# A change to a kernel

A Trainium2 kernel in Tile. Each change is traced through the code before it is run; then its result is given, and at the end why.

## The inputs

From the reference program:

~~~python
D_MODEL = 1024
BATCH = 1
SEQ = 512
DEPTH = 2
GRID_W = 64
CTX_LEN = 256
HEAD_DIM = 64
GROUP_WIDTH = D_MODEL // 4
D_MIX = 4 * GROUP_WIDTH
BLOCK = 128
WINDOW = 128
A_HEADS = GROUP_WIDTH // HEAD_DIM
A_KV = A_HEADS // 2
B_HEADS = GROUP_WIDTH // HEAD_DIM
B_KV = B_HEADS // 2
C_HEADS = GROUP_WIDTH // HEAD_DIM
C_DK = HEAD_DIM
C_DV = HEAD_DIM
C_CHUNK = 128
M_HEADS = GROUP_WIDTH // HEAD_DIM
M_HEADDIM = HEAD_DIM
M_GROUPS = 2
M_DSTATE = 128
M_CONV = 3
M_CHUNK = 128
M_WIDTH = M_HEADS * M_HEADDIM
CONV_CH = M_WIDTH + 2 * M_GROUPS * M_DSTATE
D_FF = 4 * D_MODEL
ROPE_BASE = 10000.0
EPS = 1e-6
SPLIT_SIZES = (
    A_HEADS * HEAD_DIM, A_KV * HEAD_DIM, A_KV * HEAD_DIM,
    B_HEADS * HEAD_DIM, B_KV * HEAD_DIM, B_KV * HEAD_DIM,
    C_HEADS * C_DK, C_HEADS * C_DK, C_HEADS * C_DV, C_HEADS * C_DV,
    4 * C_HEADS,
    M_WIDTH, M_WIDTH, M_GROUPS * M_DSTATE, M_GROUPS * M_DSTATE,
    2 * M_HEADS,
)
N_IN = int(sum(SPLIT_SIZES))
~~~

The reference program's inputs, by name, type and shape:

~~~text
x: float32 [1, 512, 1024]
c: float32 [1, 1024]
ctx: float32 [1, 256, 1024]
c_ctx: float32 [1024]
w_ada: float32 [2, 1024, 6144]
b_ada: float32 [2, 6144]
g_norm1: float32 [2, 1024]
g_norm2: float32 [2, 1024]
w_in: float32 [2, 1024, 3096]
sink_a: float32 [2, 4]
g_q_b: float32 [2, 64]
g_k_b: float32 [2, 64]
b_igate: float32 [2, 2, 4]
b_fgate: float32 [2, 2, 4]
g_mlstm: float32 [2, 256]
conv_w: float32 [2, 3, 768]
conv_b: float32 [2, 768]
a_log: float32 [2, 2, 4]
dt_bias: float32 [2, 2, 4]
d_skip: float32 [2, 4]
g_ssm: float32 [2, 256]
w_out: float32 [2, 1024, 1024]
w_ff1: float32 [2, 1024, 4096]
w_ff2: float32 [2, 4096, 1024]
g_final: float32 [1024]
~~~

## The kernel

This version passes the check below. Parts that the changes do not touch are left out, as marked.

~~~python
from contextlib import ExitStack
import concourse.bass as bass
import concourse.tile as tile
from concourse import mybir
from concourse._compat import with_exitstack
F32 = mybir.dt.float32
F32R = mybir.dt.float32r
I32 = mybir.dt.int32
BF16 = mybir.dt.bfloat16
AF = mybir.ActivationFunctionType
ALU = mybir.AluOpType
AX = mybir.AxisListType
PSUM = bass.MemoryType.PSUM
DRAM = bass.MemoryType.DRAM
P = 128
NL = 512
NX = 256
NT = NX + NL
NJ = NT // P
DEPTH = 2
EPS = 1e-6
BIG = 1e30
LN2 = 0.6931471805599453
C_BADA, C_G1, C_G2, C_CW, C_CB, C_GM, C_GS, C_GB, C_GF = 0, 48, 56, 64, 82, 88, 90, 92, 94
NPC = 102
R_SINK, R_GATE, R_ALOG, R_DSK = 0, 4, 28, 36
NPR = 40
K_ID, K_LE, K_GE, K_HI = 0, 128, 256, 384
NCST = 386
G_CQ, G_CK, G_CO, G_DX, G_DB, G_DC, G_CV, G_AQ, G_ABK, G_BQ, G_ABV = range(11)
FILL_D = ((1.0, 0.75, 0.42, 1.0, 4.6), (0.24, 0.75, 1.15, 0.7, 5.2))
FILL_C = ((0.5, 0.75, 1.0, 2.0), (0.57, 0.75, 1.3, 3.2))
FILL_CB = ((2.3, 0.4, 2.0, 4.0, 2.72), (0.67, 0.34, 1.34, 4.0, 0.94))
FILL_A = ((2.94, 4.67), (5.1, 7.62))
ORDERS = ([0, 1, 2, 3, 4, 5], [1, 0, 5, 4, 3, 2])
@with_exitstack
def tile_hybrid_backbone(ctx, tc, xin, cin, wada, wopen, win0, win, wout, wf1, wf2, pcol, prow, cst, rope, out):
    nc = tc.nc
    V, S, G, TE, SY = nc.vector, nc.scalar, nc.gpsimd, nc.tensor, nc.sync
    sb = ctx.enter_context(tc.tile_pool(name="sb", bufs=1))
    ps = ctx.enter_context(tc.tile_pool(name="ps", bufs=1, space=PSUM))
    dr = ctx.enter_context(tc.tile_pool(name="dr", bufs=1, space=DRAM))
    cnt = [0]
    def T(shape, dt=F32, tag=None, bufs=1, name=None):
        cnt[0] += 1
        nm = f"{name or tag}_{cnt[0]}"
        return sb.tile(list(shape), dt, tag=tag or nm, bufs=bufs, name=nm)
    slots = [0]
    def k6(role, shape, dt=F32, name="k6"):
        return T(shape, dt, f"k6_{slots[0][role]}", 1, name)
    def k3(shape, dt=F32R, name="k3"):
        return T(shape, dt, "k3", 16, name)
    def k4(shape, dt=F32, name="k4"):
        return T(shape, dt, "k4", 4, name)
    def ta(shape, dt=F32, name="ta"):
        return T(shape, dt, "ta", 5, name)
    def tf(shape, dt=F32, name="tf"):
        return T(shape, dt, "tf", 3, name)
    def th_(shape, dt=F32, name="th"):
        return T(shape, dt, "th", 4, name)
    def sm(shape, tag, dt=F32, bufs=1):
        return T(shape, dt, "s_" + tag, bufs, tag)
    def pt(shape, tag, bufs):
        cnt[0] += 1
        return ps.tile(list(shape), F32, tag=tag, bufs=bufs, name=f"{tag}_{cnt[0]}")
    def bulk(shape=(P, 512)):
        return pt(shape, "bulk", 2)
    def mx(shape=(P, 512)):
        return pt(shape, "mx", 2)
    def s2():
        return pt((P, 2, 512), "s2", 2)
    def mm(o, l, r, start=True, stop=True):
        return TE.matmul(o, lhsT=l, rhs=r, start=start, stop=stop)
    def act(o, i, f, bias=None, scale=1.0, accum=None):
        kw = {}
        if bias is not None:
            kw["bias"] = bias
        if accum is not None:
            kw["accum_out"] = accum
        return S.activation(o, i, f, scale=scale, **kw)
    def tt(o, a, b, op):
        return V.tensor_tensor(o, a, b, op)
    def ts(o, a, s1, s2_, op0, op1=None):
        if op1 is None:
            return V.tensor_scalar(o, a, s1, None, op0)
        return V.tensor_scalar(o, a, s1, s2_, op0, op1)
    def stt(o, a, s, b, op0, op1):
        return V.scalar_tensor_tensor(o, a, s, b, op0, op1)
    def bc(ap, shape, axis=-1):
        return ap.unsqueeze(len(ap.shape) if axis == -1 else axis).to_broadcast(list(shape))
    cs = T((P, NCST), name="cst")
    cc = sm((P, 8, 2), "cc")
# ... lines 93 to 96 left out
    def load_row(l):
        SY.dma_start(prs[l], prow[l:l + 1, :].to_broadcast([P, NPR]))
    for q in range(4):
        SY.dma_start(xr[q], xin[:, 2 * q:2 * q + 2, :])
# ... lines 101 to 103 left out
    SY.dma_start(pcs[0], pcol[0])
    ident = cs[:, K_ID:K_ID + P]
    ones = T((P, 1), name="ones")
    G.memset(ones, 1.0)
    onesb = T((P, 1), BF16, name="onesb")
    G.memset(onesb, 1.0)
    zer = T((P, 1), name="zer")
    G.memset(zer, 0.0)
# ... lines 112 to 121 left out
    stt(sil, sth, 1.0, sil, ALU.add, ALU.mult)
    V.tensor_copy(idb, ident)
    ts(mkp, cs[:, K_LE:K_LE + P], BIG, -BIG, ALU.mult, ALU.add)
    ts(mkn, cs[:, K_GE:K_GE + P], BIG, -BIG, ALU.mult, ALU.add)
    last_dma = [None]
    def wload(srcs):
        res = []
        for src in srcs:
            _, nk, n = src.shape
            per = 4 if n <= P else 2
            step = per if n <= 256 else 1
            for k in range(0, nk, per):
                h = T((P, per, n), F32R, "wh", 6)
                lo = T((P, per, n), F32R, "wl", 6)
                for q in range(0, per, step):
                    raw = T((P, step, n), F32, "wraw", 4)
                    last_dma[0] = SY.dma_start(raw, src[:, k + q:k + q + step, :]).ins
                    hv, lv = h[:, q:q + step], lo[:, q:q + step]
                    act(hv, raw, AF.Copy)
                    tt(lv, raw, hv.bitcast(F32), ALU.subtract)
                res += [(h[:, q, :], lo[:, q, :]) for q in range(per)]
        return res
    def rsq(out_, src, scale, eps):
        n = src.shape[1]
        v = sm((P, 24), "rv")[:, 0:n]
        y = sm((P, 24), "ry")[:, 0:n]
        w = sm((P, 24), "rw")[:, 0:n]
        ts(v, src, scale, eps, ALU.mult, ALU.add)
        ts(y.bitcast(I32), v.bitcast(I32), -0.5, float(0x5F3759DF), ALU.mult, ALU.add)
        tt(w, y, y, ALU.mult)
        tt(w, w, v, ALU.mult)
        stt(w, w, -10.0 / 3.0, w, ALU.add, ALU.mult)
        stt(y, w, 5.0, y, ALU.add, ALU.mult)
        tt(w, y, y, ALU.mult)
        stt(w, w, -0.5 * 0.375 ** 3, v, ALU.mult, ALU.mult)
        stt(out_, w, 1.5 * 0.375, y, ALU.add, ALU.mult)
    LAT = slice(NX, NT)
    CTX = slice(0, NX)
    MAPS = (tuple(range(12)), (7, 1, 5, 3, 9, 2, 6, 10, 8, 4, 0, 11))
    XOUT_ROLES = (3, 4, 0, 11)
    slots[0] = MAPS[0]
    raw_roles = [0, 1, 2, 4, 5, 6, 7, 8]
    def ada_rows(o, k, w):
        for g in range(4):
            i, m = g % 2, g // 2
            mm(o[32 * g:32 * g + 32, :], silw[:, 2 * (k + i):2 * (k + i) + 32], w[:, i, m * P:(m + 1) * P], k == 0, k == 6)
    def ada_cols(l, cb, row, oc):
        TE.transpose(oc, row, ident)
        r = sm((P, 2, 2), "adr", bufs=2)
        V.tensor_reduce(r, oc.rearrange("p (m g i v) -> p v m g i", m=2, g=2, v=2)[:, :, :, :, 0], AX.X, ALU.add)
        tt(mods[l][:, :, 2 * cb:2 * cb + 2], r,
           pcs[l][:, C_BADA + 2 * cb:C_BADA + 2 * cb + 2].unsqueeze(1).to_broadcast([P, 2, 2]), ALU.add)
    def ada_load(i, cb):
        raws = []
        for kh in range(2):
            raws.append(k6(raw_roles[(2 * i + kh) % 8], (P, 4, 256), name="adaw"))
            SY.dma_start(raws[kh], wada[0, cb, kh])
        return raws
    def ada_first(raws, cb):
        pt_ = mx((P, 256))
        o, oc = pt_[:, 0:P], pt_[:, P:256]
        for kh in range(2):
            for k in range(0, 4, 2):
                ada_rows(o, 4 * kh + k, raws[kh][:, k:k + 2, :])
        row = T((P, P), F32, "adrow", 2)
        act(row, o, AF.Copy)
        ada_cols(0, cb, row, oc)
    ada0 = {"i": 8, "raws": None, "pend": None}
    def ada0_load():
        cb = ada0["i"]
        if cb < 24 and ada0["raws"] is None:
            ada0["raws"] = [T((P, 2, 256), F32, "ada", 4) for _ in range(4)]
            for q in range(4):
                SY.dma_start(ada0["raws"][q], wada[0, cb, q // 2][:, 2 * (q % 2):2 * (q % 2) + 2, :])
    def ada0_finish():
        if ada0["pend"] is not None:
            cb, row = ada0["pend"]
            ada_cols(0, cb, row, bulk((P, P)))
            ada0["pend"] = None
    def ada0_step():
        ada0_finish()
        cb = ada0["i"]
        if cb >= 24:
            return
        o = bulk((P, P))
        for q in range(4):
            ada_rows(o, 2 * q, ada0["raws"][q])
        row = T((P, P), F32, "adrow", 2)
        act(row, o, AF.Copy)
        ada0.update(i=cb + 1, raws=None, pend=(cb, row))
    ada_state = {"i": 0, "pend": None}
    def ada_finish():
# ... lines 214 to 219 left out
        for v in range(nv):
            for m in range(2):
                for t, part in enumerate(parts[v]):
                    mm(ap_[:, v, m:m + 1], part[:, m * P:(m + 1) * P], ones if nv == 2 else onesb, t == 0, t == len(parts[v]) - 1)
        for v in range(nv):
            tt(mods[1][:, v, 2 * cb:2 * cb + 2], ap_[:, v, :], pcs[1][:, C_BADA + 2 * cb:C_BADA + 2 * cb + 2], ALU.add)
    def ada_step():
# ... lines 227 to 231 left out
        with tc.high_priority(offset=-1000000):
            acc = k4((P, nv, 2, 256), name="acc")
            for q in range(4):
                w = ta((P, 2, 256), name="adar")
                SY.dma_start(w, wada[1, cb, q // 2][:, 2 * (q % 2):2 * (q % 2) + 2, :])
                for v in range(nv):
                    dst = acc[:, v] if q == 0 else ta((P, 2, 256), name="adap")
                    for r in range(2):
                        act(dst[:, r, :], w[:, r, :], AF.Copy, scale=sil[:, 2 * q + r, v:v + 1])
# ... lines 241 to 254 left out
    def feat(W, m, acts, sl, tile=bulk):
        o = tile((P, sl.stop - sl.start))
        ms = slice(m * P, (m + 1) * P)
        n = len(W)
        for k in range(n):
            h, lo = W[k]
            ah, al = acts[k]
            mm(o, h[:, ms], ah[:, sl], k == 0, False)
            mm(o, h[:, ms], al[:, sl], False, False)
            mm(o, lo[:, ms], ah[:, sl], False, k == n - 1)
        return o
    def tok_group(W, j, acts, n):
        o = bulk((P, n))
        js = slice(j * P, (j + 1) * P)
        for k in range(8):
            h, lo = W[k]
            ah, al = acts[k]
            mm(o, ah[:, js], h, k == 0, False)
            mm(o, ah[:, js], lo, False, False)
            mm(o, al[:, js], h, False, k == 7)
        return o
    def split_act(src, h, lo, sl):
        act(h[:, sl], src, AF.Copy)
        tt(lo[:, sl], src, h[:, sl].bitcast(F32), ALU.subtract)
    class Rms:
        def __init__(self, n, group=8, eng=V, tile=tf, late=False):
            self.n, self.nj, self.i, self.group, self.eng, self.tile, self.late = n, n // P, 0, group, eng, tile, late
            self.col, self.parts = None, []
        def add(self, x):
            q = self.tile((P, self.n), name="sq")
            act(q, x, AF.Square)
            if self.i % self.group == 0:
                self.part = q
            else:
                self.eng.tensor_tensor(self.part, self.part, q, ALU.add)
            self.i += 1
            if self.i % self.group == 0 or self.i == 8:
                self.parts.append(self.part)
                if not self.late:
                    self.sums()
        def sums(self):
            for part in self.parts:
                first, last = self.col is None, self.i == 8 and part is self.parts[-1]
                if first:
                    self.col = mx((P, self.nj))
                for i in range(self.nj):
                    mm(self.col[:, i:i + 1], part[:, i * P:(i + 1) * P], ones, first and i == 0, last and i == self.nj - 1)
            self.parts = []
        def row(self):
            self.sums()
            r = sm((P, 4), "rc", bufs=2)[:, 0:self.nj]
            rsq(r, self.col, 1.0 / 1024.0, EPS)
            row = mx((P, self.n))
            for i in range(self.nj):
                mm(row[:, i * P:(i + 1) * P], r[:, i:i + 1].to_broadcast([P, P]), ident)
            return row
    def norm_scale(l, v, g0, sc0, cs_=slice(0, 8)):
        s = sm((P, 8), "sc", bufs=4)
        stt(s[:, cs_], mods[l][:, v, sc0 + cs_.start:sc0 + cs_.stop], 1.0, pcs[l][:, g0 + cs_.start:g0 + cs_.stop], ALU.add, ALU.mult)
        return s
    def norm_chunk(xv, sl, s, sh, row, h, lo, pool=False):
        t = ta((P, sl.stop - sl.start), name="xn")
        stt(t, xv, s, row, ALU.mult, ALU.mult)
        if pool:
            act(t, t, AF.Identity, bias=sh)
            act(h[:, sl], t, AF.Copy)
            G.tensor_tensor(lo[:, sl], t, h[:, sl].bitcast(F32), ALU.subtract)
            return
        act(h[:, sl], t, AF.Identity, bias=sh)
        stt(lo[:, sl], t, sh, h[:, sl].bitcast(F32), ALU.add, ALU.subtract)
    class Stream:
        def __init__(self):
            self.gen, self.credit, self.total = None, 0.0, 0.0
        def start(self, granules, total):
            assert self.gen is None
            self.gen, self.credit, self.total, self.gate = self._run(granules), 0.0, total, None
        def _run(self, granules):
            nxt = granules[0][0]()
            for i, (_, groups, *gate) in enumerate(granules):
                W = nxt
                if i + 1 < len(granules):
                    nxt = granules[i + 1][0]()
                if gate:
                    yield gate[0]
                for g in groups:
                    yield from g(W)
        def fill(self, t):
            self.credit += t
            self.total -= t
            while self.credit > 0 and self.gen is not None:
                if self.gate is not None and not self.gate():
                    return
                self.gate = None
# ... lines 348 to 358 left out
        def flush(self):
            self.fill(1e9)
            assert self.gen is None
# ... lines 362 to 364 left out
    def g_feat(m, acts, sl, evac):
        def run(W):
# ... lines 367 to 370 left out
            for k in range(len(W)):
                if todo is not None and k == len(W) // 2:
                    todo()
                h, lo = W[k]
# ... lines 375 to 390 left out
                mm(o, ah[:, js], h, k == 0, False)
                mm(o, ah[:, js], lo, False, False)
                mm(o, al[:, js], h, False, k == 7)
                if k < 7:
                    yield n / 800.0
            evac(o)
            yield n / 800.0
        return run
    def g_do(f, t=0.05):
        def run(W):
            f()
            yield t
        return run
    xspill = dr.tile([P, 8, NL], F32, name="xspill")
    def new_h():
        return [(k3((P, NT), name="h"), k3((P, NT), name="hl")) for _ in range(8)]
    def norm1(st, sl, v):
        row = st.row()
        s = norm_scale(1, v, C_G1, 8)
        for c in range(8):
            norm_chunk(xr[c // 2][:, c % 2, sl], sl, s[:, c:c + 1], mods[1][:, v, c:c + 1], row, *hs[c], pool=c % 2 == 0)
    def norm_out(st, sl, last):
        row = st.row()
        r = T((P, 2, 256), F32, "ada", 4, "fr")[:, 0, :]
        act(r, row, AF.Copy)
        for q in range(4):
            t = ta((P, 2, 256), name="fin")
            for m in range(2):
                if last and (q, m) not in ((1, 1), (2, 1), (3, 1)):
                    tt(t[:, m, :], xr[q][:, m, sl], row, ALU.mult)
                else:
                    G.tensor_tensor(t[:, m, :], xr[q][:, m, sl], r, ALU.mult)
            SY.dma_start(out[:, 2 * q:2 * q + 2, sl.start - NX:sl.stop - NX], t)
    nst = {}
    for l in range(DEPTH):
        slots[0] = MAPS[l]
        need = l < DEPTH - 1
        pc_, pr_, md = pcs[l], prs[l], mods[l]
        first_tok = [2, 3, 4, 5, 0, 1]
        out_tok = first_tok if need else list(range(2, 6))
        segs_out = [LAT, CTX] if need else [LAT]
        def snake(segs):
            return [(0, sl) for sl in segs] + [(1, sl) for sl in segs[::-1]]
        if l == 0:
            raws0 = [ada_load(i, (4, 0)[i]) for i in range(2)]
            W0 = wload([wopen[i, 0] for i in range(2)])
            col = mx((P, NJ))
            for q in range(4):
                sq = [k3((P, NT), F32, name="sq") for _ in range(2)]
                for i in range(2):
                    act(sq[i], xr[q][:, i, :], AF.Square)
                for sl in (LAT, CTX):
                    tt(sq[0][:, sl], sq[0][:, sl], sq[1][:, sl], ALU.add)
                    for j in range(sl.start // P, sl.stop // P):
                        mm(col[:, j:j + 1], sq[0][:, j * P:(j + 1) * P], ones, q == 0 and j == 2, q == 3 and j == 1)
            rj = sm((P, NJ), "rj")
            rsq(rj, col, 1.0 / 1024.0, EPS)
            prow_ = s2()
            for j in first_tok:
                i = (j - 2) % NJ
                mm(prow_[:, i // 4, (i % 4) * P:(i % 4 + 1) * P], rj[:, j:j + 1].to_broadcast([P, P]), ident)
            rowx = k4((P, NT), name="rowx")
            rows = [rowx[:, LAT], rowx[:, CTX]]
            prows = [prow_[:, 0, :], prow_[:, 1, 0:NX]]
            hs = new_h()
            pav, pf = [s2(), bulk()], [s2(), bulk()]
            def cond(q, raws=None):
                for i in range(2):
                    cb = (4 + q, q)[i]
                    ada_first(raws[i] if raws else ada_load(2 * q + i, cb), cb)
            cond(0, raws0)
            for l_ in range(DEPTH):
                load_row(l_)
            SY.dma_start(pcs[1], pcol[1])
            def stage(q, sl):
                i = 0 if sl is LAT else 1
                s = norm_scale(l, i, C_G1, 8, slice(2 * q, 2 * q + 2))
                for c in (2 * q, 2 * q + 1):
                    norm_chunk(xr[c // 2][:, c % 2, sl], sl, s[:, c:c + 1], md[:, i, c:c + 1], (rows if q else prows)[i], *hs[c], pool=c % 2 == 1)
                if q == 0:
                    act(rows[i], prows[i], AF.Copy)
            for q in range(4):
                for sl in (LAT, CTX):
                    stage(q, sl)
                W = wload([wopen[i, q] for i in range(2)]) if q else W0
                WT, WF = W[:2], W[2:]
                if q < 3:
                    cond(q + 1)
                else:
                    ada0_load()
                for k in (2 * q, 2 * q + 1):
                    ah, al = hs[k]
                    h, lo = WT[k % 2]
                    for j in first_tok:
                        o = pav[0][:, (j - 2) // 2, 256 * (j % 2):256 * (j % 2) + 256] if j >= 2 else pav[1][:, 256 * j:256 * j + 256]
                        js = slice(j * P, (j + 1) * P)
                        mm(o, ah[:, js], h, k == 0 and j % 2 == 0, False)
                        mm(o, ah[:, js], lo, False, False)
                        mm(o, al[:, js], h, False, k == 7 and j % 2 == 1)
                    h, lo = WF[k % 2]
                    for m in range(2):
                        ms = slice(m * P, (m + 1) * P)
                        parts = [(pf[0][:, m, :], LAT, k == 0, k == 7),
                                 (pf[1][:, 256 * m:256 * m + 256], CTX, k == 0 and m == 0, k == 7 and m == 1)]
                        for o, sl, first, _ in parts:
                            mm(o, h[:, ms], ah[:, sl], first, False)
                            mm(o, h[:, ms], al[:, sl], False, False)
                        for o, sl, _, last in parts:
                            mm(o, lo[:, ms], ah[:, sl], False, last)
        def granule(g, m=None):
            ms = slice(0, 256) if m is None else slice(m * P, (m + 1) * P)
            return wload([win[l, g, kh][:, :, ms] for kh in range(2)])
        def rotate(pp, g, a, rp):
            qs = tf((P, NL), name="qs")
            for b in range(4):
                o_ = slice(32 * b, 32 * b + 32)
                i_ = slice(32 * (b ^ 1), 32 * (b ^ 1) + 32)
# ... lines 508 to 515 left out
        def put_q(src, eo, sl):
            E, O = eo[0][:, sl], eo[1][:, sl]
            act(E[0:64], src[0:64], AF.Copy)
            act(O[64:128], src[64:128], AF.Copy)
            tt(E[64:128], src[0:64], E[0:64].bitcast(F32), ALU.subtract)
            tt(O[0:64], src[64:128], O[64:128].bitcast(F32), ALU.subtract)
        def put_k(src, khl_, sl):
            for b in range(2):
                own = slice(64 * b, 64 * b + 64)
                oth = slice(64 - 64 * b, 128 - 64 * b)
                H, L = khl_[b][:, 0, sl], khl_[b][:, 1, sl]
                act(H[own], src[own], AF.Copy)
                tt(L[own], src[own], H[own].bitcast(F32), ALU.subtract)
                V.tensor_copy(H[oth], H[own].bitcast(F32))
                act(L[oth], L[own].bitcast(F32), AF.Copy)
        def load_rope():
            rp = k4((P, 2, NL), name="rope")
            SY.dma_start(rp, rope)
            return rp
# ... lines 535 to 539 left out
        def attend_s(a, kv, j):
# ... lines 541 to 546 left out
            else:
                band = [b for b in (j - 1, j, j + 1) if 2 <= b < NJ]
            nk = NX + P * len(band)
            blocks = [0, 1] + band
            b0 = band[0] * P if band else NX
            half = nk // 2 if nk > 512 else nk
            nb = nk // half
# ... lines 554 to 557 left out
            for e in range(2):
                sp = s2()
                q = eo[e][:, js]
                for b in range(nb):
                    segs = []
                    lo_, hi_ = b * half, (b + 1) * half
                    if lo_ < NX:
                        segs.append((0, lo_, min(hi_, NX) - lo_))
                    if hi_ > NX:
                        s0 = max(lo_, NX)
                        segs.append((s0 - lo_, b0 + s0 - NX, hi_ - s0))
                    if len(segs) == 2 and segs[1][1] == segs[0][1] + segs[0][2]:
                        segs = [(0, segs[0][1], segs[0][2] + segs[1][2])]
                    mms = []
# ... lines 572 to 574 left out
                    if a == "A":
                        for i, bl in enumerate(blocks):
                            if bl >= 2 and bl != j:
                                mk = mkp if bl < j else mkn
                                k0, k1 = i * P, (i + 1) * P
# ... lines 580 to 586 left out
                hd = 2 * kv + e
                V.tensor_reduce(me, sv, AX.XY, ALU.max)
                if a == "A":
                    ts(me, me, -0.125, nsk[:, hd:hd + 1], ALU.mult, ALU.min)
# ... lines 591 to 601 left out
            R = th_((P, P), name="R")
            V.tensor_copy(R.rearrange("p (e v) -> p e v", e=2), bc(den, (P, 2, 64)))
            return a, kv, j, blocks, Ps, R
        def attend_v(st, yt, mid, f):
            a, kv, j, blocks, Ps, R = st
            js = slice(j * P, (j + 1) * P)
            pv = mx((P, 512))
            nblk = len(blocks)
            def pv_round(i0, n2, pth, ptl):
                for i in range(n2):
                    bl = blocks[i0 + i]
                    mm(pv[:, 0:256], VS[a][:, kv, bl, :], pth[:, i, :], i0 + i == 0, False)
                    mm(pv[:, 0:256], VS[a][:, kv, bl, :], ptl[:, i, :], False, i0 + i == nblk - 1)
            prev = None
            for i0 in range(0, nblk, 2):
                n2 = min(2, nblk - i0)
                tp = mx((P, n2, 2, P))
                for i in range(n2):
                    for e in range(2):
                        TE.transpose(tp[:, i, e, :], Ps[e][:, (i0 + i) * P:(i0 + i + 1) * P], ident)
                ptl = ta((P, n2, 256), F32R, name="ptl")
                pth = ta((P, n2, 256), F32R, name="pth")
                tpf = tp.rearrange("p i e q -> p i (e q)")
                act(pth, tpf, AF.Copy)
# ... lines 626 to 633 left out
            pv_round(*prev)
            TE.transpose(pv[:, 256:384], R, ident)
            tm = th_((P, P), name="tm")
            act(tm[0:64], pv[64:128, 0:P], AF.Copy)
# ... lines 638 to 648 left out
                def mid():
                    if i + 1 < len(units):
                        cur[0] = attend_s(a, *units[i + 1])
# ... lines 652 to 656 left out
        VS = {a: k6(r, (P, 2, NJ, P), F32R, name="VS") for a, r in (("A", 4), ("B", 5))}
# ... lines 658 to 661 left out
        def q_a(m, sl, pp):
            put_q(rotate(pp, None, tf((P, NL), name="ra"), rp) if sl is LAT else pp, eos["A", m], sl)
        def v_ab(o, j0, n):
            ov = o.rearrange("p (j a b v) -> p a b j v", a=2, b=2, v=64)
            for ai, a in enumerate("AB"):
                act(VS[a][:, :, j0:j0 + n, 0:64], ov[:, ai], AF.Copy)
                tt(VS[a][:, :, j0:j0 + n, 64:128], ov[:, ai], VS[a][:, :, j0:j0 + n, 0:64].bitcast(F32), ALU.subtract)
        if l == 0:
            xr = None
            W = wload([win[l, G_AQ, kh][:, :, P:256] for kh in range(2)])
            v_ab(pav[1], 0, 2)
            put_k(pf[1][:, 0:256], khl["A"], CTX)
            q_a(0, CTX, pf[1][:, 256:512])
            put_k(rotate(pf[0][:, 0, :], None, tf((P, NL), name="ra"), rp), khl["A"], LAT)
            q_a(0, LAT, pf[0][:, 1, :])
            for i in range(2):
                v_ab(pav[0][:, i, :], 2 + 2 * i, 2)
            for sl in segs_out:
                q_a(1, sl, feat(W, 0, hs, sl, mx))
            ada0_step()
        else:
            W = granule(G_ABV)
            WK = granule(G_ABK, 0)
            pav = s2()
            for k in range(8):
                ah, al = hs[k]
                h, lo = W[k]
                for j in range(2, NJ):
                    o = pav[:, (j - 2) // 2, 256 * (j % 2):256 * (j % 2) + 256]
                    js = slice(j * P, (j + 1) * P)
                    mm(o, ah[:, js], h, k == 0 and j % 2 == 0, False)
                    mm(o, ah[:, js], lo, False, False)
                    mm(o, al[:, js], h, False, k == 7 and j % 2 == 1)
            norm1(nst[0], CTX, 1)
            for q in range(4):
                SY.dma_start(xspill[:, 2 * q:2 * q + 2, :], xr[q][:, :, LAT])
            xr = None
            put_k(rotate(feat(WK, 0, hs, LAT), None, tf((P, NL), name="ra"), rp), khl["A"], LAT)
            for i in range(2):
                v_ab(pav[:, i, :], 2 + 2 * i, 2)
            for j in range(2):
                v_ab(tok_group(W, j, hs, 256), j, 1)
            put_k(feat(WK, 0, hs, CTX), khl["A"], CTX)
            W = granule(G_AQ)
            for m in range(2):
                q_a(m, LAT, feat(W, m, hs, LAT))
        GT = sm((P, NJ, 24), "GT")
# ... lines 709 to 715 left out
        drows = dr.tile([P, P], F32, name="drows", tag="drows", bufs=2)
        drv = drows.rearrange("(q r) t -> q (r t)", r=32)
        dt = u
        def gates():
            X = th_((P, NJ, 16), name="X")
# ... lines 721 to 738 left out
            ts(X[:, :, 0:8], u[:, :, 0:8], -1.0, None, ALU.mult)
            stt(X[:, :, 8:16], u[:, :, 8:16], -1.0, an.unsqueeze(1).to_broadcast([P, NJ, 8]), ALU.mult, ALU.mult)
            ln, d_ = u[:, :, 0:8], e[:, :, 0:8]
            ts(d_, u[:, :, 8:16], 1e-30, None, ALU.max)
# ... lines 743 to 750 left out
            mm(cp[:, 48:96], cs[:, K_GE:K_GE + P], X[:, :, 1::2])
            mm(cp[:, 96:192], ones.to_broadcast([P, P]), X)
            for d in range(2):
                V.tensor_copy(cum[:, :, d::2], cp[:, d * 48:(d + 1) * 48].rearrange("p (j c) -> p j c", j=NJ))
            V.tensor_copy(tot, cp[:, 96:192].rearrange("p (j c) -> p j c", j=NJ))
            tt(aS, GT[:, :, 0:8], cum[:, :, 0:8], ALU.subtract)
            R = th_((P, P), name="R")
# ... lines 758 to 762 left out
            rt = bulk((P, P))
            TE.transpose(rt, R, ident)
            RS = th_((P, P), name="RS")
            V.tensor_copy(RS, rt)
            V.tensor_tensor_scan(RS[0:24, :], zer[0:24].to_broadcast([24, P]), rt[0:24, :], -BIG, op0=ALU.add, op1=ALU.max)
            V.tensor_tensor_scan(RS[32:56, ::-1], zer[32:56].to_broadcast([24, P]), rt[32:56, ::-1], -BIG, op0=ALU.add, op1=ALU.max)
            yield
            me_ps = bulk((P, 48))
            mm(me_ps[:, 0:24], RS[:, 127:128].to_broadcast([P, P]), cs[:, K_ID:K_ID + 24])
            mm(me_ps[:, 24:48], RS[:, 0:1].to_broadcast([P, P]), cs[:, K_ID + 32:K_ID + 56])
            ME = sm((P, NJ, 8), "ME")
            for d in range(2):
# ... lines 775 to 785 left out
            MR = th_((P, 64), name="MR")
# ... lines 787 to 790 left out
            mr_ps = bulk((64, P))
            TE.transpose(mr_ps, MR, ident)
            tt(RS[0:64], RS[0:64], mr_ps, ALU.max)
            SY.dma_start(drows, RS)
            yield
            mt_ps = bulk((P, P))
            TE.transpose(mt_ps, RS, ident)
            tt(E4[:, 0], aS, Mm, ALU.subtract)
            tt(E4[:, 1], mp, Mm, ALU.subtract)
# ... lines 800 to 837 left out
        def ev_z(j):
            def run(o):
                if zs_[0] is None:
                    zs_[0] = k6(1, (P, NJ, 256), name="zs")
                tt(GT[:, j, :], o[:, 0:24], pr_[:, R_GATE:R_GATE + 24], ALU.add)
                if j in out_tok:
                    th = tf((P, 256), name="thz")
                    act(th, o[:, 24:280], AF.Tanh, scale=0.5)
                    stt(zs_[0][:, j, :], th, 1.0, o[:, 24:280], ALU.add, ALU.mult)
            return run
        def ev_conv(i, m, sl):
            def run(pp):
                if fD[i] is None:
                    fD[i] = k6((2, 9, 10)[i], (P, 2, NT), name="fD")
                c, n = 2 * i + m, sl.stop - sl.start
                uu = fD[i][:, m, sl]
                act(uu, pp, AF.Identity, scale=cwh[:, 6 + c:7 + c], bias=cwh[:, 18 + c:19 + c])
                stt(uu[:, 1:n], pp[:, 0:n - 1], cwh[:, c:c + 1], uu[:, 1:n], ALU.mult, ALU.add)
                stt(uu[:, 0:n - 1], pp[:, 1:n], cwh[:, 12 + c:13 + c], uu[:, 0:n - 1], ALU.mult, ALU.add)
                th = tf((P, n), name="thd")
                act(th, uu, AF.Tanh)
                stt(uu, th, 1.0, uu, ALU.add, ALU.mult)
            return run
        grs = [(lambda: wload([win0[l]]),
                spread([g_tok(j, hs, 280, ev_z(j)) for j in first_tok] + [gstep], 2))]
        for i, g in enumerate((G_DX, G_DB, G_DC)):
            gs = []
            od = snake([LAT, CTX] if need or i < 2 else [LAT])
            gs = [g_feat(m, hs, sl, ev_conv(i, m, sl)) for m, sl in od]
            gs = gs[:len(od) // 2] + [gstep] + gs[len(od) // 2:] + [gstep]
# ... lines 868 to 877 left out
        def ev_v(j):
            def run(o):
                if "v1" not in kv_t:
                    kv_t["v1"] = k6(0, (P, NJ, 4, 65), name="v1")
                    G.memset(kv_t["v1"][:, :, :, 64:65], 1.0)
                act(kv_t["v1"][:, j, :, 0:64], o.rearrange("p (h v) -> p h v", v=64), AF.Copy)
            return run
        def ev_c(name, role, m, sl, scale):
            def run(o):
                if name not in kv_t:
                    kv_t[name] = k6(role, (P, 2, NT), name=name)
                act(kv_t[name][:, m, sl], o, AF.Copy, scale=scale)
            return run
        grs = [(lambda: granule(G_CV), spread([g_tok(j, hs, 256, ev_v(j)) for j in first_tok], 1)),
               (lambda: granule(G_CK), spread([g_feat(m, hs, sl, ev_c("kT", 2, m, sl, 1.0)) for m, sl in snake([LAT, CTX])], 1)),
               (lambda: granule(G_CQ), spread([g_feat(m, hs, sl, ev_c("qT", 6, m, sl, 0.125)) for m, sl in snake(segs_out)], 1))]
        stream.start(grs, 6 * t_tok + 2 * (t_lat + t_ctx) + 2 * (t_lat + (t_ctx if need else 0)) + 3 * t_ada)
# ... lines 895 to 898 left out
        for j in range(NJ):
            for src, dst, e in ((fX, xtok, 0), (fB, btok, 1)):
                xp = mx((P, 256))
                for m in range(2):
                    TE.transpose(xp[:, m * P:(m + 1) * P], src[:, m, j * P:(j + 1) * P], ident)
                if e:
                    act(dst[:, j, :], xp, AF.Copy)
# ... lines 906 to 911 left out
        for st in range(5):
            hp = mx((P, 2, 256))
            for d in range(2):
                j = ORDERS[d][st]
                xw = ta((P, 4, 64), name="xw")
                tt(xw, xtok[:, j, :].rearrange("p (h v) -> p h v", v=64), bc(D3[:, 1, j, d::2], (P, 4, 64)), ALU.mult)
                xwf = xw.rearrange("p h v -> p (h v)")
# ... lines 919 to 928 left out
        def d_raw(j):
            js = slice(j * P, (j + 1) * P)
            raw = mx((P, 2, P))
            for g in range(2):
                mm(raw[:, g, :], fB[:, g, js], fC[:, g, js])
            return raw
        raws = [d_raw(out_tok[0])]
        for ji, j in enumerate(out_tok):
            js = slice(j * P, (j + 1) * P)
            raw = raws[ji]
            CB = k4((P, 2, 4, P), name="CB")
            SY.dma_start(CB.rearrange("p d h t -> p d (h t)"),
                         drv[2:4, j * 512:(j + 1) * 512].unsqueeze(0).to_broadcast([P, 2, 512]))
            G.affine_select(out=CB[:, 0], in_=CB[:, 0], pattern=[[0, 4], [1, P]], compare_op=ALU.is_ge, fill=-BIG, base=0, channel_multiplier=-1)
            G.affine_select(out=CB[:, 1], in_=CB[:, 1], pattern=[[0, 4], [-1, P]], compare_op=ALU.is_ge, fill=-BIG, base=0, channel_multiplier=1)
# ... lines 944 to 946 left out
            W_ = ta((P, 4, P), name="W")
            tt(W_, CB[:, 0], CB[:, 1], ALU.add)
            Wg = W_.rearrange("p (g h) t -> p g h t", g=2)
            tt(Wg, Wg, raw.unsqueeze(2).to_broadcast([P, 2, 2, P]), ALU.mult)
            fill(wa * fD_)
            if ji + 1 < nout:
                raws.append(d_raw(out_tok[ji + 1]))
            o2 = s2()
            for d in range(2):
                for g in range(2):
                    mm(o2[:, 0, d * 256 + g * P:d * 256 + (g + 1) * P], fC[:, g, js], hst[d][:, j, g * P:(g + 1) * P])
            fill(wb * fD_)
            for h in range(4):
                mm(o2[:, 1, h * 64:(h + 1) * 64], W_[:, h, :], xtok[:, j, h * 64:(h + 1) * 64])
            yi = ta((P, 2, 4, 64), name="yi")
            tt(yi, o2[:, 0, :].rearrange("p (d h v) -> p d h v", d=2, h=4),
               bc(D3[:, 0, j].rearrange("p (h d) -> p d h", d=2), (P, 2, 4, 64)), ALU.mult)
            ysk = ta((P, 256), name="ysk")
            yif = yi.rearrange("p d h v -> p d (h v)")
            G.tensor_tensor(ysk.rearrange("p (h v) -> p h v", v=64), xtok[:, j, :].rearrange("p (h v) -> p h v", v=64),
# ... lines 967 to 971 left out
            act(ysk, zs[:, j, :], AF.Square, accum=ssD[:, j:j + 1])
        rsq(ssD[:, tsl], ssD[:, tsl], 1.0 / 256.0, 4.0 * EPS)
        fill(wc * fD_)
        yD = k6(4, (P, 2, NT), name="yD")
        for j in out_tok:
            js = slice(j * P, (j + 1) * P)
            act(zs[:, j, :], zs[:, j, :], AF.Copy, scale=ssD[:, j:j + 1])
            yp = mx((P, 256))
            for m in range(2):
                TE.transpose(yp[:, m * P:(m + 1) * P], zs[:, j, m * P:(m + 1) * P], ident)
            for m in range(2):
                act(yD[:, m, js], yp[:, m * P:(m + 1) * P], AF.Copy, scale=pc_[:, C_GS + m:C_GS + m + 1])
# ... lines 984 to 989 left out
        def ev_o(j):
            return lambda o: act(tho[:, j, :], o, AF.Tanh, scale=0.5)
        def norm_b(dst, sl, g, sqs):
            def run(pp):
                sq = tf((P, sl.stop - sl.start), name="bsq")
                act(sq, pp, AF.Square)
                if sl is LAT:
                    rotate(pp, g, dst, rp)
                else:
                    act(dst, pp, AF.Copy, scale=g)
                sqs.append(sq)
            return run
        kcs = {n: sm((P, NJ, 2), "kc" + n) for n in ("k", "q0", "q1")}
        def col_b(n, sl, sqs):
            def run():
                sq = sqs.pop(0)
                nj, j0 = (sl.stop - sl.start) // P, sl.start // P
                kc = bulk((P, nj, 2))
                for i in range(nj):
                    mm(kc[:, i, :], sq[:, i * P:(i + 1) * P], cs[:, K_HI:K_HI + 2])
                V.tensor_copy(kcs[n][:, j0:j0 + nj, :], kc)
            return run
        def rsq_b(n, j0=0):
            def run():
                v = kcs[n][:, j0:NJ, :].rearrange("p j h -> p (j h)")
                rsq(v, v, 1.0 / 64.0, EPS)
                if n != "k":
                    m = int(n[1])
                    ts(rq[:, j0:NJ, 2 * m:2 * m + 2], kcs[n][:, j0:NJ, :], 0.125, None, ALU.mult)
            return run
        def apply_k(sl):
            def run():
                n = sl.stop - sl.start
                nj, j0 = n // P, sl.start // P
                R = tf((P, nj, P), name="kR")
                V.tensor_copy(R.rearrange("p j (h v) -> p (j h) v", v=64),
                              bc(kcs["k"][:, j0:j0 + nj, :].rearrange("p j h -> p (j h)"), (P, 2 * nj, 64)))
                kw = bulk((P, n))
                for i in range(nj):
                    TE.transpose(kw[:, i * P:(i + 1) * P], R[:, i, :], ident)
                tt(kB[:, sl], kB[:, sl], kw, ALU.mult)
            return run
        sqk, sqq = [], []
        jq = 0 if need else 2
        segs_q = (LAT, CTX) if need else (LAT,)
        grs = [(lambda: granule(G_CO), spread([g_tok(j, hs, 256, ev_o(j)) for j in out_tok], 1))]
        def later(*fs):
            return g_do(lambda: mids.append(lambda: [f() for f in fs]), 0.4 * len(fs))
        gs = [g_feat(0, hs, sl, norm_b(kB[:, sl], sl, gb[:, 1:2], sqk)) for sl in (LAT, CTX)]
        grs.append((lambda: granule(G_ABK, 1), spread(gs, 1)))
        def gq(m, sl):
            return g_feat(m, hs, sl, norm_b(qB[:, m, sl], sl, gb[:, 0:1], sqq))
        def cq(m):
            return later(*[col_b(f"q{m}", sl, sqq) for sl in segs_q], rsq_b(f"q{m}", jq))
        gs = [later(*[col_b("k", sl, sqk) for sl in (LAT, CTX)], rsq_b("k")), gq(0, LAT)]
        gs += [gq(0, CTX)] if need else []
        gs += [cq(0), g_do(apply_k(LAT), 0.5), g_do(apply_k(CTX), 0.5), gq(1, LAT)]
        gs += [gq(1, CTX)] if need else []
        gs += [cq(1)]
        grs.append((lambda: granule(G_BQ), spread(gs, 1)))
# ... lines 1050 to 1053 left out
        for j in range(NJ):
            kp = mx((P, 256))
            for m in range(2):
                TE.transpose(kp[:, m * P:(m + 1) * P], kT[:, m, j * P:(j + 1) * P], ident)
            act(ktok[:, j, :], kp, AF.Copy)
            fill(wt * fC_)
        SC = k6(10, (P, 2, NJ, 2, 65), name="SC")
        for d in range(2):
            G.memset(SC[:, d, ORDERS[d][0]], 0.0)
        for st in range(5):
            kv_ = mx((P, 2, 2, 65))
            vws = []
            for d in range(2):
                j = ORDERS[d][st]
                vw = ta((P, 4, 65), name="vw")
                tt(vw, v1[:, j], bc(E4[:, 0, j, d::2], (P, 4, 65)), ALU.mult)
                vws.append(vw)
# ... lines 1071 to 1083 left out
        def c_raw(j):
            js = slice(j * P, (j + 1) * P)
            raw = s2()
            for q in range(2):
                for e in range(2):
                    er = slice(64 * e, 64 * e + 64)
                    mm(raw[:, e, q * P:(q + 1) * P], kT[er, q, js], qT[er, q, js])
            return raw
        asl = slice(0 if need else NX, NT)
        HALVES = [slice(NX, NX + 256), slice(NX + 256, NT)]
        ys = [None] * 8
        def split_y(i, src):
            hh, ll = k3((P, NT), name="yh"), k3((P, NT), name="yl")
            split_act(src[:, asl], hh, ll, asl)
            ys[i] = (hh, ll)
        xr = []
        def load_x():
            q = len(xr)
            xr.append(k6(XOUT_ROLES[q], (P, 2, NT), name="x"))
            if l == 0:
                SY.dma_start(xr[q], xin[:, 2 * q:2 * q + 2, :])
            else:
                SY.dma_start(xr[q][:, :, LAT], xspill[:, 2 * q:2 * q + 2, :])
        def add_res(pp, sl, c, gi):
            xv = xr[c // 2][:, c % 2, sl]
            stt(xv, pp, md[:, 0 if sl.start >= NX else 1, gi + c:gi + c + 1], xv, ALU.mult, ALU.add)
        def ev_res(sl, c, gi):
            return lambda o: add_res(o, sl, c, gi)
        NE = NX + 2
# ... lines 1113 to 1132 left out
        def load_b(cb):
            W = wload([wout[l, cb, 1][:, 2:4]])
            late.append((W, cb))
            return W
        def g_last(m, i, cb):
            def evac(o):
                add_res(o, fsegs[i][0], 2 * cb + m, 16)
                x_chunk(i, 2 * cb + m)
            return lambda W: g_feat(m, [(yS[k][:, 0, :], yS[k][:, 1, :]) for k in range(2)], fsegs[i][0], evac)(W)
# ... lines 1142 to 1157 left out
        def c_norm(js_):
            t4 = slice(4 * js_[0], 4 * js_[-1] + 4)
            rsq(ssC[:, t4], ssC[:, t4], 1.0 / 64.0, EPS)
        def c_fin(j):
            js = slice(j * P, (j + 1) * P)
            yn = tho[:, j, :].rearrange("p (h v) -> p h v", v=64)
            G.tensor_tensor(yn, yn, bc(ssC[:, 4 * j:4 * j + 4], (P, 4, 64)), ALU.mult)
            yp = mx((P, 256))
            for m in range(2):
                TE.transpose(yp[:, m * P:(m + 1) * P], tho[:, j, m * P:(m + 1) * P], ident)
            for m in range(2):
                act(yC[:, m, js], yp[:, m * P:(m + 1) * P], AF.Copy, scale=gmh[:, m:m + 1])
        for ji, j in enumerate(out_tok):
# ... lines 1171 to 1177 left out
            MB = k4((P, 2, 4, P), name="MB")
# ... lines 1179 to 1228 left out
        for sl in (LAT, CTX):
# ... lines 1230 to 1249 left out
        def split_b(m, sl):
            if m not in yS:
                yS[m] = k6((7, 1)[m], (P, 2, NT), F32R, name="yS")
            split_act(yB[:, m, sl], yS[m][:, 0, :], yS[m][:, 1, :], sl)
        def done_b(kv, j):
            if j % 2 == 1:
                split_b(kv, slice((j - 1) * P, (j + 1) * P))
            if kv == 1 and j == (5 if need else 3):
                ready.add("B")
# ... lines 1259 to 1265 left out
        def put_row(i):
            sl = fsegs[i][0]
            row = rms[i].row()
            if need or i == 0:
                rowt.append(tf((P, sl.stop - sl.start if need else NL), name="row"))
            act(rowt[-1] if need else rowt[0][:, i * 256:i * 256 + 256], row, AF.Copy)
# ... lines 1272 to 1278 left out
        AT_ROLES = ((9, 2, 6, 10), (8, 7, 1, 5))
        psegs = [(0, slice(NE, NE + NL)), (1, slice(0, NE))] if need else [(0, slice(0, NE)), (1, slice(NE, NE + 256))]
        def whole():
            for c in range(8):
                t = T((P, NL), F32, "ada", 4, "xn") if c % 2 == 0 else ta((P, NL), name="xn")
                nrm.append(t)
                G.tensor_tensor(t, xr[c // 2][:, c % 2, LAT], rowt[0], ALU.mult)
                act(t, t, AF.Identity, scale=sc2[0][:, c:c + 1], bias=md[:, 0, 24 + c:25 + c])
                put_whole(c, 1)
        def put_whole(c, i):
            dst = slice(NE + 256 * i, NE + 256 * i + 256)
            split_act(nrm[c][:, 256 * i:256 * i + 256], h2[c][0][:, dst], h2[c][1][:, dst], slice(0, 256))
        nrm = []
        def ffn1(b):
# ... lines 1293 to 1295 left out
            for cb in range(2):
                W = wload([wf1[l, 2 * b + cb, kh] for kh in range(2)])
# ... lines 1298 to 1342 left out
        def ahead():
            nonlocal hs
            if l == 0:
                hs = new_h()
                norm1(nst[LAT.start], LAT, 0)
            else:
                norm_out(nst[HALVES[0].start], HALVES[0], False)
        def ffn2(b, at):
# ... lines 1351 to 1373 left out
            for cb in range(4):
                W = wload([wf2[l, b, cb]])
# ... lines 1376 to 1402 left out
_INS = ["xin", "cin", "wada", "wopen", "win0", "win", "wout", "wf1", "wf2", "pcol", "prow", "cst", "rope"]
_OUTS = [((128, 8, 512), "float32")]
def _arrange(inputs):
# ... lines 1406 to 1408 left out
    def feat(t):
        return t.T.reshape(8, 128, -1).transpose(1, 0, 2)
    r["xin"] = np.concatenate([feat(a["ctx"][0]), feat(a["x"][0])], axis=2)
    r["cin"] = np.stack([a["c"][0].reshape(8, 128).T, a["c_ctx"].reshape(8, 128).T], axis=2)
    def blocks(w, n):
        d, k, m = w.shape
        return w.reshape(d, k // 512, 4, 128, m // n, n).transpose(0, 4, 1, 3, 2, 5)
# ... lines 1416 to 1422 left out
    def heads(start, n):
        return np.concatenate([start + 64 * h + perm for h in range(n)])
    def run(start, n):
        return np.arange(start, start + n)
    def hd(start):
        return [start + d * 4 + h for h in range(4) for d in range(2)]
# ... lines 1429 to 1444 left out
    def cols(v):
        return v.reshape(-1, 128).T
    pc, pr = [], []
    for l in range(depth):
        gb = [np.tile(a[n][l][p], 2)[:, None] for n in ("g_q_b", "g_k_b") for p in (perm,)]
# ... lines 1450 to 1471 left out
def kernel(**inputs):
# ... lines 1473 to 1478 left out
    for name in _INS:
        v = laid[name]
        arrays[f"in_{name}_dram"] = v
        args.append(nc.dram_tensor(f"in_{name}_dram", v.shape, mybir.dt.from_np(v.dtype), kind="ExternalInput").ap())
    for i, (shape, dtype) in enumerate(_OUTS):
        args.append(nc.dram_tensor(f"out_{i}_dram", shape, mybir.dt.from_np(_np.dtype(dtype)), kind="ExternalOutput").ap())
# ... lines 1485 to 1490 left out
~~~

## The check

Each version is built for the chip and then run in the instruction-level simulator with its race detector on. The run must end, and the outputs must be finite and agree with the reference within bounds. A version can fail by a data race, a semaphore race, a deadlock, NaN or inf, wrong values, a read of memory that it has not written, or a refusal by the build. The simulator fills memory that was never written with NaN and refuses most reads of bytes that still belong to an earlier tile. Tile gives a tile its slot at its first write; tiles of one tag take their slots in the order in which the code first writes them, while other ready work may be reordered; a deadlock over slots is found when the kernel is built.

## Change 1, to the kernel above

~~~diff
--- before.py
+++ after.py
@@ -435,6 +435,7 @@
             raws0 = [ada_load(i, (4, 0)[i]) for i in range(2)]
             W0 = wload([wopen[i, 0] for i in range(2)])
             col = mx((P, NJ))
+            junk = s2()
             for q in range(4):
                 sq = [k3((P, NT), F32, name="sq") for _ in range(2)]
                 for i in range(2):
@@ -443,6 +444,8 @@
                     tt(sq[0][:, sl], sq[0][:, sl], sq[1][:, sl], ALU.add)
                     for j in range(sl.start // P, sl.stop // P):
                         mm(col[:, j:j + 1], sq[0][:, j * P:(j + 1) * P], ones, q == 0 and j == 2, q == 3 and j == 1)
+                for i in range(4):
+                    mm(junk[:, i % 2, :], onesb.to_broadcast([P, P]), sq[1].bitcast(BF16)[:, 0:NL])
             rj = sm((P, NJ), "rj")
             rsq(rj, col, 1.0 / 1024.0, EPS)
             prow_ = s2()
~~~

### Trace

1. Hunk one adds `junk = s2()`: tag `s2`, bufs 2, fp32 (128, 2, 512), so two PSUM banks, on the l = 0 path. Hunk two adds, in each of four trips of `q`, four matmuls into `junk[:, i % 2, :]`. The stationary operand is `onesb` broadcast to [128, 128]; the moving operand is `sq[1].bitcast(BF16)[:, 0:NL]`. No explicit semaphore is touched.

2. PSUM space: `bulk` 2 banks, `mx` 2 banks, `s2` 2 slots of 2 banks, 8 in total. The hunk raises no `bufs`, so the total remains 8.

3. Does the extra `s2` tile block a later one? Before, the order was `prow_`, `pav[0]`, `pf[0]`. Now `junk` takes slot 0, `prow_` slot 1, `pav[0]` slot 0 and `pf[0]` slot 1. The last access of `junk` is its matmul at q = 3, i = 3, and nothing it needs comes after `pav[0]`. `prow_` is last read by `stage(0, ...)`: `norm_chunk` with `prows`, then `act(rows[i], prows[i], AF.Copy)`. Both stages precede the first `pf[0]` matmul in the code and need neither `pav` nor `pf`. No cycle forms.

4. Does stale `junk` data leak into `pav[0]`? For j = 2, k = 0 the start flag is set, columns 0:256 of the first bank are overwritten, and the bank's bits are cleared. For j = 3 the flag is off, yet columns 256:512 have clear bits, so they too are overwritten. The second bank behaves alike with j = 4 and 5. The Trainium skill's PSUM page gives this bank-wide clear of bits, not data. Old bytes, finite or not, never enter the accumulation.

5. Does the flag disturb `col`? It accumulates in an `mx` tile, from q = 0, j = 2 to q = 3, j = 1. `junk` lies in other banks and its zero regions stay there. Both `mm` defaults are True, so each junk matmul is its own group: i = 0 and 2 write bank 0, i = 1 and 3 bank 1, 512 fp32 columns or 2 KiB each. All are on TensorE.

6. Operand legality: both operands are BF16 in SBUF, with K = 128, M = 128, N = 512. `onesb` is filled by `G.memset(onesb, 1.0)` earlier, and zero-step stationary broadcasts are a valid element step of 0. The bitcast widens 768 fp32 elements to 1536 BF16 elements; 0:512 covers bytes 0 to 1023, inside the 3072-byte row. The start is element aligned.

7. Who writes those bytes? `act(sq[i], xr[q][:, i, :], AF.Square)` writes all 768 columns of `sq[1]` at every q. The `tt` calls write only `sq[0]` and read `sq[1]`. The read is of written bytes. Of 16 `k3` slots, the eight `sq` tiles take eight; `new_h()` needs 16, and reuse must await the junk reads, which depend on `sq[1]`, `onesb` and `junk`. Tile tracks that dependency, so there is neither a race nor a cycle.

8. Which values do the BF16 elements hold? `sq` is F32, not a converted BF16 copy. Each fp32 word is read as two BF16 values: the high half is a truncated square, while the low half is the lower 16 mantissa bits taken as sign, exponent and mantissa. Its exponent field is fp32 bits 14 to 7. If all eight are ones, the BF16 value is inf or NaN.

9. How often does this occur? Each q exposes 128 × 256 = 32768 words at columns 0 to 255, the context part of `xr[q]`. With full fp32 activations, the low bits of a square are close to uniform: about 1/256 match, or 128 words at q = 0, and as many at q = 1, q = 2 and q = 3. Columns of `junk` sum over 128 partitions with weight 1.0, so one NaN fills a whole column. Near-maximum exponents may also sum to inf. The filling of inputs is not printed; were they rounded to BF16, the squares would have zero low bits including bit 7, and the pattern could not arise. The high/low splits of activations in the kernel point to full fp32 input.

10. Does it reach the output? Nothing reads `junk`, and step 4 closes the reuse. The outputs would remain right, but the non-finite values are produced on the way, by the first junk matmul at q = 0, and a check of intermediate results would meet them there.

11. Weighing: slots, banks, written bytes and dependencies all close. The one fault found is the reinterpretation of fp32 squares as BF16, which yields NaN or inf in PSUM for nearly any fp32 input. The forecast is a stop on non-finite values on the way; the remaining chance of passing rests on their going unexamined because `junk` is never read.

Verdict before the run: it produces NaN or inf (chance of passing: 36 in 100).

### Result

The version produced NaN or inf.

~~~text
NonfiniteError: sq_34_124 has 121 nan elements, 0.18463134765625%
~~~

## Trying a fix

Step 8 found this fault. The message names the operand `sq_34_124`, not `junk`; 121 NaN at 0.18463134765625% means 65536 elements, the 128 × 512 BF16 view. A repair needs finite BF16 elements from `sq[1]`: its odd ones, the high halves, retain the dependency that paces the matmuls.

~~~diff
--- before.py
+++ after.py
@@ -446,5 +446,5 @@
                         mm(col[:, j:j + 1], sq[0][:, j * P:(j + 1) * P], ones, q == 0 and j == 2, q == 3 and j == 1)
                 for i in range(4):
-                    mm(junk[:, i % 2, :], onesb.to_broadcast([P, P]), sq[1].bitcast(BF16)[:, 0:NL])
+                    mm(junk[:, i % 2, :], onesb.to_broadcast([P, P]), sq[1].bitcast(BF16)[:, 1:2 * NL:2])
             rj = sm((P, NJ), "rj")
             rsq(rj, col, 1.0 / 1024.0, EPS)
~~~

Each odd BF16 element holds the sign, exponent and top mantissa bits of a finite square, so it is finite, as is a sum over 128 partitions. The slice takes 512 elements from 1536, all written. Slots, banks and group flags stay as they were. The new risk is the step of 2 in the moving operand, at a start of 2 bytes; `X[:, :, 1::2]` is already a stepped moving operand, and the start is element-aligned, so a pass is likely. Chance of passing: 91 in 100.

The patched version passed the check.

The run confirms that the stepped slice clears the non-finite operand and that nothing else in the change fails the check; the patched version was not run on a chip. The patch cures the fault for the check: the operand is now finite, and the bank layout and loop stay. The slice now spans fp32 words 0 to 511 instead of 0 to 255. The patch gives up no junk matmul, and the printed lines show no other place to mend.

## Why change 1 failed

A bitcast converts nothing, so a BF16 view of fp32 data is finite throughout only if both halves of each word decode to finite values. The check looks at the operand's values, whether or not the product is read. Before the change the squares went to `mm` only as fp32, in the sums for `col`, so their low mantissa bits were never taken as an exponent.

By the code, nothing reads `junk`, and the next tile in its slot, `pav[0]`, opens each bank with the start flag. By the Trainium skill's PSUM page that clears the bank's bits, so the first write to each column replaces old data. So no harm to a chip's outputs follows from the non-finite values (not run).

On a chip. Only the checker objects to this; by the code and the pages no harm to the result on a chip follows (not run).

The trace in hindsight. The forecast was right. Step 8 decided it, by taking fp32 bits 14 to 7 as a BF16 exponent, and step 9 put a number on it: "128 words at q = 0", NaN and inf together, close to the count reported. One placement is off. Step 10 has the values "produced on the way, by the first junk matmul"; the message names `sq`, so they are already present in the operand view before any product exists. Step 11 repeats this with "NaN or inf in PSUM". The result settles two doubts: step 9's, whether the inputs might be BF16-rounded, since such squares would give no low-half NaN, and step 11's, whether a matmul whose product is never read goes unexamined: its operand was examined. The pass of the patched version, whose slice takes no low half, bears out step 8.

To carry over. When a throwaway matmul takes its operand through `bitcast` from fp32 to BF16, work out what the low halves decode to: the simulator checks operand values even where the product is never read.
